# A change to a kernel

A Trainium2 kernel in Tile. Each change is traced through the code before it is run; then its result is given, and at the end why.

## The reference

~~~python
import jax, jax.numpy as jnp
from jax import lax
import numpy as np
D_MODEL = 1024
BATCH = 1
SEQ = 512
DEPTH = 1
GDN_HEADS = 8
GDN_DK = 128
GDN_DV = 128
GDN_CONV = 4
GDN_CHUNK = 64
FOX_HEADS = 8
FOX_DH = 128
FOX_BLOCK = 128
D_FF = 4 * D_MODEL
EPS = 1e-6
GDN_QK_W = GDN_HEADS * GDN_DK
GDN_V_W = GDN_HEADS * GDN_DV
FOX_W = FOX_HEADS * FOX_DH
IN_SPLITS = (GDN_QK_W, GDN_QK_W, GDN_V_W, GDN_V_W, GDN_HEADS, GDN_HEADS,
             FOX_W, FOX_W, FOX_W, FOX_HEADS, D_MODEL, D_MODEL)
N_IN = sum(IN_SPLITS)
kernel_name = "hybrid_gdn_fox_gated_merge_block"
def rmsnorm(x, g):
    xf = x.astype(jnp.float32)
    y = xf * lax.rsqrt(jnp.mean(xf * xf, axis=-1, keepdims=True) + EPS)
    return (y * g.astype(jnp.float32)).astype(x.dtype)
def l2norm(x):
    xf = x.astype(jnp.float32)
    return xf * lax.rsqrt(jnp.sum(xf * xf, axis=-1, keepdims=True) + EPS)
def to_heads(x, n_heads):
    b, t, w = x.shape
    return x.reshape(b, t, n_heads, w // n_heads).transpose(0, 2, 1, 3)
def causal_depthwise_conv(x, w):
    k_width = w.shape[0]
    t = x.shape[1]
    xp = jnp.pad(x, ((0, 0), (k_width - 1, 0), (0, 0)))
    y = xp[:, 0:t] * w[0]
    for i in range(1, k_width):
        y = y + xp[:, i:i + t] * w[i]
    return y
def gated_delta_rule_chunked(q, k, v, g, beta):
    b, h, t, dk = q.shape
    dv = v.shape[-1]
    c = GDN_CHUNK
    n = t // c
    q = q.reshape(b, h, n, c, dk)
    k = k.reshape(b, h, n, c, dk)
    v = v.reshape(b, h, n, c, dv)
    g = g.reshape(b, h, n, c)
    beta = beta.reshape(b, h, n, c)
    G = jnp.cumsum(g, axis=-1)
    diff = G[..., :, None] - G[..., None, :]
    tri_incl = jnp.tril(jnp.ones((c, c), dtype=bool))
    tri_strict = jnp.tril(jnp.ones((c, c), dtype=bool), -1)
    decay = jnp.where(tri_incl, jnp.exp(jnp.where(tri_incl, diff, 0.0)), 0.0)
    kk = jnp.einsum('bhncd,bhnsd->bhncs', k, k)
    a_mat = jnp.where(tri_strict, beta[..., None] * kk * decay, 0.0)
    eye = jnp.eye(c, dtype=jnp.float32)
    rhs = jnp.concatenate([v * beta[..., None], k * (beta * jnp.exp(G))[..., None]], axis=-1)
    a_full = jnp.broadcast_to(a_mat + eye, (b, h, n, c, c))
    sol = lax.linalg.triangular_solve(a_full, rhs, left_side=True, lower=True,
                                      unit_diagonal=True)
    value, k_cum = sol[..., :dv], sol[..., dv:]
    attn_intra = jnp.einsum('bhncd,bhnsd->bhncs', q, k) * decay
    q_dec = q * jnp.exp(G)[..., None]
    g_last = G[..., -1:]
    k_dec = k * jnp.exp(g_last - G)[..., None]
    chunk_decay = jnp.exp(g_last[..., 0])
    def step(s, inp):
        value_c, kcum_c, attn_c, qdec_c, kdec_c, dec_c = inp
        v_new = value_c - jnp.einsum('bhcd,bhde->bhce', kcum_c, s)
        o = (jnp.einsum('bhcd,bhde->bhce', qdec_c, s)
             + jnp.einsum('bhcs,bhse->bhce', attn_c, v_new))
        s = s * dec_c[..., None, None] + jnp.einsum('bhcd,bhce->bhde', kdec_c, v_new)
        return s, o
    xs = tuple(jnp.moveaxis(a, 2, 0) for a in (value, k_cum, attn_intra, q_dec, k_dec, chunk_decay))
    s0 = jnp.zeros((b, h, dk, dv), jnp.float32)
    _, o = lax.scan(step, s0, xs)
    return jnp.moveaxis(o, 0, 2).reshape(b, h, t, dv)
def forgetting_attention(q, k, v, log_f):
    t = q.shape[2]
    cum = jnp.cumsum(log_f, axis=-1)
    scale = FOX_DH ** -0.5
    outs = []
    for i in range(t // FOX_BLOCK):
        q0 = i * FOX_BLOCK
        q1 = q0 + FOX_BLOCK
        s = (jnp.einsum('bhqd,bhkd->bhqk', q[:, :, q0:q1], k[:, :, :q1]) * scale
             + cum[:, :, q0:q1, None] - cum[:, :, None, :q1])
        mask = (q0 + jnp.arange(FOX_BLOCK))[:, None] >= jnp.arange(q1)[None, :]
        p = jax.nn.softmax(jnp.where(mask, s, -jnp.inf), axis=-1)
        outs.append(jnp.einsum('bhqk,bhkd->bhqd', p, v[:, :, :q1]))
    return jnp.concatenate(outs, axis=2)
def setup_inputs(seed: int = 0) -> dict:
    key = jax.random.key(seed)
    ks = jax.random.split(key, 20)
    f32 = jnp.float32
    def nrm(k, shape, fan_in):
        return jax.random.normal(k, shape, f32) * (fan_in ** -0.5)
    def gain(k, shape):
        return 1.0 + 0.02 * jax.random.normal(k, shape, f32)
    dt = jnp.exp(jax.random.uniform(ks[5], (DEPTH, GDN_HEADS), f32,
                                    minval=float(np.log(1e-3)), maxval=float(np.log(1e-1))))
    return {
        "x": jax.random.normal(ks[0], (BATCH, SEQ, D_MODEL), f32),
        "norm_mix_g": gain(ks[1], (DEPTH, D_MODEL)),
        "w_in": nrm(ks[2], (DEPTH, D_MODEL, N_IN), D_MODEL),
        "gdn_conv_w": nrm(ks[3], (DEPTH, GDN_CONV, 2 * GDN_QK_W + GDN_V_W), GDN_CONV),
        "gdn_a_log": jnp.log(jax.random.uniform(ks[4], (DEPTH, GDN_HEADS), f32, minval=1.0, maxval=16.0)),
        "gdn_dt_bias": dt + jnp.log(-jnp.expm1(-dt)),
        "gdn_norm_g": gain(ks[6], (DEPTH, GDN_DV)),
        "fox_q_norm_g": gain(ks[7], (DEPTH, FOX_DH)),
        "fox_k_norm_g": gain(ks[8], (DEPTH, FOX_DH)),
        "fox_f_bias": jax.random.uniform(ks[9], (DEPTH, FOX_HEADS), f32, minval=2.0, maxval=6.0),
        "w_proj_gdn": nrm(ks[10], (DEPTH, GDN_V_W, D_MODEL), GDN_V_W),
        "w_proj_fox": nrm(ks[11], (DEPTH, FOX_W, D_MODEL), FOX_W),
        "w_out": nrm(ks[12], (DEPTH, D_MODEL, D_MODEL), D_MODEL),
        "norm_mlp_g": gain(ks[13], (DEPTH, D_MODEL)),
        "w_up": nrm(ks[14], (DEPTH, D_MODEL, D_FF), D_MODEL),
        "w_down": nrm(ks[15], (DEPTH, D_FF, D_MODEL), D_FF),
    }
def reference(x, norm_mix_g, w_in, gdn_conv_w, gdn_a_log, gdn_dt_bias, gdn_norm_g,
              fox_q_norm_g, fox_k_norm_g, fox_f_bias, w_proj_gdn, w_proj_fox, w_out,
              norm_mlp_g, w_up, w_down):
    f32 = jnp.float32
    b, t, _ = x.shape
    split_idx = [int(i) for i in np.cumsum(IN_SPLITS)[:-1]]
    for l in range(DEPTH):
        u = rmsnorm(x, norm_mix_g[l])
        proj = u @ w_in[l]
        (gq, gk, gv, gz, ga, gb, fq, fk, fv, ff, gate_a, gate_b) = jnp.split(proj, split_idx, axis=-1)
        qkv = jax.nn.silu(causal_depthwise_conv(jnp.concatenate([gq, gk, gv], axis=-1), gdn_conv_w[l]))
        cq, ck, cv = jnp.split(qkv, [GDN_QK_W, 2 * GDN_QK_W], axis=-1)
        qh = l2norm(to_heads(cq, GDN_HEADS)) * (GDN_DK ** -0.5)
        kh = l2norm(to_heads(ck, GDN_HEADS))
        vh = to_heads(cv, GDN_HEADS).astype(f32)
        beta = jax.nn.sigmoid(gb.astype(f32)).transpose(0, 2, 1)
        g = (-jnp.exp(gdn_a_log[l].astype(f32))
             * jax.nn.softplus(ga.astype(f32) + gdn_dt_bias[l].astype(f32))).transpose(0, 2, 1)
        o_a = gated_delta_rule_chunked(qh, kh, vh, g, beta).transpose(0, 2, 1, 3)
        z = gz.reshape(b, t, GDN_HEADS, GDN_DV).astype(f32)
        o_a = rmsnorm(o_a, gdn_norm_g[l]) * jax.nn.silu(z)
        y_a = o_a.reshape(b, t, GDN_V_W).astype(x.dtype) @ w_proj_gdn[l]
        fqh = rmsnorm(to_heads(fq, FOX_HEADS), fox_q_norm_g[l]).astype(f32)
        fkh = rmsnorm(to_heads(fk, FOX_HEADS), fox_k_norm_g[l]).astype(f32)
        fvh = to_heads(fv, FOX_HEADS).astype(f32)
        log_f = jax.nn.log_sigmoid(ff.astype(f32) + fox_f_bias[l].astype(f32)).transpose(0, 2, 1)
        o_b = forgetting_attention(fqh, fkh, fvh, log_f).transpose(0, 2, 1, 3)
        y_b = o_b.reshape(b, t, FOX_W).astype(x.dtype) @ w_proj_fox[l]
        merged = jax.nn.sigmoid(gate_a) * y_a + jax.nn.sigmoid(gate_b) * y_b
        h = x + merged @ w_out[l]
        hn = rmsnorm(h, norm_mlp_g[l])
        x = h + jnp.square(jax.nn.relu(hn @ w_up[l])) @ w_down[l]
    return x
_drawn_inputs = setup_inputs
def setup_inputs(seed=0):
    import zlib
    import numpy as np
    out = dict(_drawn_inputs(seed))
    spreads = {}
    factors = {'norm_mix_g': 4.378,
     'gdn_norm_g': 8.0,
     'fox_q_norm_g': 8.0,
     'fox_k_norm_g': 8.0,
     'norm_mlp_g': 12.158}
    for name, (base, spread) in spreads.items():
        noise = np.random.default_rng([zlib.crc32(name.encode()), seed]).standard_normal(out[name].shape)
        drawn = base * np.exp(spread * noise) if base else spread * noise
        out[name] = __import__('jax').numpy.asarray(drawn.astype(out[name].dtype))
    for name, factor in factors.items():
        out[name] = (out[name] * factor).astype(out[name].dtype)
    return out
~~~

## The kernel

This version passes the check below. Parts that the changes do not touch are left out, as marked.

~~~python
from contextlib import ExitStack
import concourse.bass as bass
import concourse.tile as tile
from concourse import mybir
from concourse.masks import (make_identity, make_lower_triangular, make_upper_triangular)
F32 = mybir.dt.float32
F32R = mybir.dt.float32r
AF = mybir.ActivationFunctionType
ALU = mybir.AluOpType
AX = mybir.AxisListType
PSUM = bass.MemoryType.PSUM
DRAM = bass.MemoryType.DRAM
P = 128
T = 512
D = 1024
KT = D // P
H = 8
NCH = T // P
EPS = 1e-6
NPG = 53
NACC = 12
NB21 = 2
LA_MLP = 3
LA_RAW_MLP = 5
PER_UNIT = 2
PIN = (400, 400, 0)
NMM = 3
NZX = 5
DC = 2
IN_AT = 6
LATE = 2
NFW = 2
NWARM = 10
NZ1 = 5
LA_NEW = 7
LA_RAW = 3
LA_SPLIT = 2
INV_STEP = (2500, 900)
def hybrid_block(tc, a, out):
    nc = tc.nc
    ctx = ExitStack()
    cp = ctx.enter_context(tc.tile_pool(name="cp", bufs=1))
    pgp = ctx.enter_context(tc.tile_pool(name="pgp", bufs=NPG))
    wraw = ctx.enter_context(tc.tile_pool(name="wraw", bufs=3))
    whl = ctx.enter_context(tc.tile_pool(name="whl", bufs=4))
    smp = ctx.enter_context(tc.tile_pool(name="smp", bufs=8))
    drp = ctx.enter_context(tc.tile_pool(name="drp", bufs=1, space=DRAM))
    mix = ExitStack()
    cm = mix.enter_context(tc.tile_pool(name="cm", bufs=1))
    rwp = mix.enter_context(tc.tile_pool(name="rwp", bufs=3))
    atp = mix.enter_context(tc.tile_pool(name="atp", bufs=1))
    sbp = mix.enter_context(tc.tile_pool(name="sbp", bufs=1))
    fxp = mix.enter_context(tc.tile_pool(name="fxp", bufs=2))
    swp = mix.enter_context(tc.tile_pool(name="swp", bufs=2))
    pmm = ctx.enter_context(tc.tile_pool(name="pmm", bufs=NMM, space=PSUM))
    psx = ExitStack()
    pat = psx.enter_context(tc.tile_pool(name="pat", bufs=8 - NMM, space=PSUM))
    n_names = [0]
    def nm(s):
        n_names[0] += 1
        return f"{s}_{n_names[0]}"
    TAGS = {"junk": 2, "proj": 4}
    TAGS_OF = {"relu": "proj", "z": "proj", "sg": "proj", "sq": "junk"}
    FOX_TAGS = ("bias", "p", "pTs")
    def page(dt=F32, s="pg"):
        if s in FOX_TAGS:
            return fxp.tile([P, T], dt, tag=s, name=nm(s))
        tag = TAGS_OF.get(s, s)
        if tag in TAGS:
            return pgp.tile([P, T], dt, tag=tag, name=nm(s), bufs=TAGS[tag])
        return pgp.tile([P, T], dt, tag="pg", name=nm(s))
    KEEP = ("ones", "ident", "c_norm_mlp_g", "ss_h", "r2_h")
    def const(shape, s, dt=F32):
        return (cp if s in KEEP else cm).tile(shape, dt, tag=s, name=s)
    def small(n, s="sm"):
        return smp.tile([P, n], F32, tag="sm", name=nm(s))
    mmfree = [f"mm{i}" for i in range(NMM)]
    def mmps(s="mm", keep=False):
        tag = mmfree.pop(0)
        t = pmm.tile([P, T], F32, tag=tag, name=nm(s), bufs=1)
        if keep:
            return t, tag
        mmfree.append(tag)
        return t
    def atps(s="at"):
        return pat.tile([P, T], F32, tag="at", name=nm(s))
    def v3(ap, n):
        return ap.rearrange("p (a b) -> p a b", a=n)
    def bc(ap, n):
        return ap.unsqueeze(2).to_broadcast(list(ap.shape) + [n])
    def cs(c):
        return slice(c * P, (c + 1) * P)
    mm = nc.tensor.matmul
    vec, act, pool = nc.vector, nc.scalar, nc.gpsimd
    def transposes(src, s):
        pt = atps(s)
        for c in range(NCH):
            nc.tensor.transpose(pt[:, cs(c)], src[:, cs(c)], ident)
        return pt
    tasks = []
    def tick():
        for t in list(tasks):
            try:
                next(t)
            except StopIteration:
                tasks.remove(t)
    def finish(*which):
        while any(t in tasks for t in which):
            tick()
    def start(gen):
        tasks.append(gen)
        return gen
    stores = []
    def store_late(dst, src):
        for _ in range(LATE):
            yield
        nc.sync.dma_start(dst, src)
# ... lines 118 to 120 left out
    NST = 7
    STREAM = [("P1", 0), ("P2", 0), ("P5", 0), ("P1", 1), ("P3", 0), ("P6", 0), ("P2", 1), ("P7", 0), ("P5", 1),
# ... lines 123 to 128 left out
    NC, NSUB = 4, 2
    ORDER = ("P1", "P2", "P5", "P3", "P6", "P7", "P4")
    MLP = [("w_o", 0, p, s_) for p, s_ in (("P1", 0), ("P2", 0), ("P1", 1), ("P2", 1))]
# ... lines 132 to 140 left out
    FACTOR = {"P1": (0, None), "P2": (3, None), "P5": (1, "P1"), "P6": (2, "P5"), "P3": (2, None), "P7": (1, "P3"),
# ... lines 142 to 146 left out
    LONE = [("P7", ("w_d", NC - 1, s_)) for s_ in range(NSUB)]
    begun = {}
    fresh = []
    def begin(n):
        nme, (w, c, s_) = seq[n]
        begun[n] = fresh[s_].tile([P, D], F32, tag="raw", name=nm("draw"))
        nc.sync.dma_start(begun[n], a[w][c, 1, s_])
    def load(n):
        nme, i = seq[n]
        if nme in FACTOR:
            w, c, s_ = i
            q, old = FACTOR[nme]
            if old is None:
                if w == "w_st":
                    raw = (swp if nme == "P1" else wraw).tile([P, D], F32, tag="raw", name=nm("sraw"))
                else:
                    raw = fresh[2 if nme == "P2" else s_].tile([P, D], F32, tag="raw", name=nm("draw"))
# ... lines 164 to 177 left out
        raw = wraw.tile([P, D], F32, tag="raw", name=nm("raw"))
# ... lines 179 to 182 left out
    def prefetch_raw(n):
        for m in range(pos[0], min(len(seq), n)):
            if m not in raws:
                load(m)
    def prefetch_new(n):
        for m in range(pos[0], min(len(seq), n)):
            if fresh and m not in raws and seq[m][0] in FACTOR and FACTOR[seq[m][0]][1] is None and seq[m][1][0] != "w_st":
                load(m)
            if seq[m] in LONE and m not in begun:
                begin(m)
    def prefetch_split(n):
        while len(units) < min(len(seq), n):
            raw, cuts = raws[len(units)]
            hi = whl.tile([P, D], F32R, tag="hi", name=nm("hi"))
# ... lines 197 to 203 left out
            lo = whl.tile([P, D], F32R, tag="lo", name=nm("lo"))
# ... lines 205 to 208 left out
    def unit(nme):
        n = pos[0]
        assert seq[n][0] == nme, (seq[n], nme)
        pos[0] += 1
        prefetch_split(n + 1 + LA_SPLIT)
        prefetch_raw(n + 1 + LA_RAW)
        prefetch_new(n + 1 + LA_NEW)
        return units[n]
    def dense(nme, rhi, rlo, cols=P):
        hi, lo = unit(nme)
        ps = mmps()
        o = ps[:cols, :]
        for k in range(KT):
            w = hi[:, k * cols:(k + 1) * cols]
            mm(o, w, rhi(k), start=(k == 0), stop=False)
            mm(o, w, rlo(k), start=False, stop=False)
        tick()
        for k in range(KT):
            mm(o, lo[:, k * cols:(k + 1) * cols], rhi(k), start=False, stop=(k == KT - 1))
        return ps
    def split(src, scale=None, dst=None):
        hi, lo = dst or (page(F32R, "hi")[:, :], page(F32R, "lo")[:, :])
        if scale is None:
            act.copy(hi, src)
            vec.tensor_tensor(lo, src, hi.bitcast(F32), op=ALU.subtract)
        else:
            act.activation(hi, src, AF.Copy, scale=scale)
            vec.scalar_tensor_tensor(lo, src, scale, hi.bitcast(F32),
                                     op0=ALU.mult, op1=ALU.subtract)
        return hi, lo
    ones = const([P, P], "ones")
    vec.memset(ones, 1.0)
    warm = const([P, 1], "warm")
    act.copy(warm, ones[:, 0:1])
    expo = const([P, 16], "expo")
    vec.memset(expo, -0.5)
    ident = const([P, P], "ident")
    make_identity(nc, ident)
    pw = atps("warm")
    for _ in range(NWARM):
        mm(pw[:, 0:P], ones, ones, start=True, stop=True)
    def small_in(name, shape, eng=None):
        t = const(shape, "c_" + name)
        (eng or nc.sync).dma_start(t, a[name])
        return t
    def small_row(name, n):
        t = const([P, n], "c_" + name)
        nc.sync.dma_start(t, a[name].partition_broadcast(P))
        return t
    mix_g = small_in("norm_mix_g", [P, KT], nc.gpsimd)
    xt = [page(s="x") for _ in range(KT)]
    for k in range(KT):
        nc.sync.dma_start(xt[k], a["xT"][k])
        if k < 2:
            prefetch_raw(2 + k)
# ... lines 264 to 268 left out
    gdn_g = small_in("gdn_norm_g", [P, 1])
    fq_g = small_in("fox_q_norm_g", [P, 1])
    fk_g = small_in("fox_k_norm_g", [P, 1])
    mlp_g = small_in("norm_mlp_g", [P, KT])
    upper = const([P, P], "upper")
    make_upper_triangular(nc, upper, diag=True)
    slow_ = const([P, P], "slow_")
    make_lower_triangular(nc, slow_, diag=False)
    slow = const([P, P], "slow", F32R)
    pool.tensor_copy(slow, slow_)
    blk_id = const([P, 32], "blk_id")
    for b in range(4):
        act.copy(blk_id[b * 32:(b + 1) * 32, :], ident[b * 32:(b + 1) * 32, b * 32:(b + 1) * 32])
    fqs = const([P, 1], "fqs")
    pool.tensor_scalar(fqs, fq_g, float(P) ** -0.5, None, op0=ALU.mult)
    def rsq(dst, src):
        pool.tensor_tensor(dst, src, expo[:, 0:src.shape[-1]], op=ALU.pow)
    def sumsq(sqs):
        pss = atps("ss")
        for c in range(NCH):
            mm(pss[:, c * 64:(c + 1) * 64], sqs[:, cs(c)], ones[:, 0:64], start=True, stop=True)
        return pss
    def inv_rms(pss, rs, rb):
        for c in range(NCH):
            vec.tensor_scalar(rs[:, c:c + 1], pss[:, c * 64:c * 64 + 1], 1.0 / D, EPS, op0=ALU.mult, op1=ALU.add)
        rsq(rs, rs)
        yield
        prb = atps("rb")
        for c in range(NCH):
            mm(prb[:, cs(c)], rs[:, c:c + 1].to_broadcast([P, P]), ident, start=True, stop=True)
        act.copy(rb, prb)
    uhi, ulo = [page(F32R, "uhi") for _ in range(KT)], [page(F32R, "ulo") for _ in range(KT)]
    rs = const([P, NCH], "rs")
    rb = const([P, T], "rb")
    def xh(k):
        return xs[k][0]
    def xl(k):
        return xs[k][1]
    def uh(k):
        return uhi[k][:, :]
    def ul(k):
        return ulo[k][:, :]
# ... lines 311 to 313 left out
    for pool_, tag, n in early:
        t = pool_.tile([P, n * T], F32R, tag=tag, name=nm("xs"))
# ... lines 316 to 336 left out
    def normalise():
        for k in range(KT):
            pool.tensor_tensor(xt[k], xt[k], rb, op=ALU.mult)
            split(xt[k], mix_g[:, k:k + 1], dst=(uh(k), ul(k)))
            nc.sync.dma_start(ud[k], xt[k])
            if k % 2:
                yield
    ud = drp.tile([KT, P, T], F32, tag="ud", name="ud")
# ... lines 345 to 348 left out
    def factors_u():
        lo, hi = slice(0, 256), slice(256, 512)
        for part in range(2):
            c = {}
            for k in (2 * part, 2 * part + 1, 2 * part + 4, 2 * part + 5):
                c[k] = page(s="ux")
                nc.sync.dma_start(c[k], ud[k])
            yield
            yield
# ... lines 358 to 360 left out
            for p in ("P5", "P7", "P6", "P3"):
                yield
                x = s1 if p == "P5" else s2
                for f in range(2):
                    k = 2 * part + f
                    o = slice(f * 256, f * 256 + 256)
                    in0, in1, op = {"P7": (c[k][:, lo], c[k][:, hi], ALU.subtract),
                                    "P5": (c[k][:, hi], c[k + 4][:, hi], ALU.subtract),
                                    "P6": (s1[:, o], c[k][:, lo], ALU.subtract),
                                    "P3": (c[k + 4][:, lo], s2[:, o], ALU.add)}[p]
                    vec.tensor_tensor(x[:, o], in0, in1, op=op)
                xh_, xl_ = split(x)
                for f in range(2):
                    o = slice(f * 256, f * 256 + 256)
                    uforms[p, 2 * part + f] = xh_[:, o], xl_[:, o]
    beta = const([P, NCH, H], "beta")
    gf = const([P, NCH, 16], "gf")
    ghi = const([P, NCH, 8], "ghi", F32R)
    glo = const([P, NCH, 8], "glo")
    kds = const([P, NCH, H], "kds")
    dec = const([P, NCH, H], "dec")
    nbe = const([P, NCH, H], "nbe")
    cc = const([P, NCH, H], "cc")
    rowd = drp.tile([3, NCH, H, P], F32, tag="rowd", name="rowd")
    def rowc(t):
        return t[:, :].unsqueeze(1).to_broadcast([P, NCH, H])
    def gates(ps):
        abT = page(s="abT")
        act.copy(abT[:64, :], ps[:64, :])
        yield from inv_rms(pss, rs, rb)
        start(normalise())
        yield
        pt = atps("abt")
        for c in range(NCH):
            mm(pt[:, c * 32:(c + 1) * 32], abT[:64, cs(c)], blk_id[0:64, :], start=True, stop=True)
        ab = const([P, NCH, 32], "ab")
        vec.tensor_tensor(ab, v3(pt[:, 0:NCH * 32], NCH), bc(rs[:, :], 32), op=ALU.mult)
        act.activation(beta, ab[:, :, 8:16], AF.Exp, scale=-1.0)
        aexp = const([P, H], "aexp")
        act.activation(aexp, alog, AF.Exp)
        yy = const([P, NCH, 16], "yy")
        vec.tensor_tensor(yy[:, :, 0:8], ab[:, :, 0:8], rowc(dtb), op=ALU.add)
# ... lines 403 to 405 left out
        vec.scalar_tensor_tensor(ee, yy, -1.0, yy, op0=ALU.mult, op1=ALU.min)
        act.activation(ee, ee, AF.Exp)
        yield
        vec.tensor_scalar(beta, beta, 1.0, None, op0=ALU.add)
        vec.reciprocal(beta, beta)
        zz = const([P, NCH, 16], "zz")
        vec.tensor_scalar(zz, ee, 2.0, None, op0=ALU.add)
        vec.reciprocal(zz, zz)
        vec.tensor_tensor(zz, zz, ee, op=ALU.mult)
        vec.tensor_tensor(ee, zz, zz, op=ALU.mult)
# ... lines 416 to 418 left out
            vec.scalar_tensor_tensor(pp, pp, 1.0 / k, ee, op0=ALU.add, op1=ALU.mult)
        vec.scalar_tensor_tensor(pp, pp, 1.0, zz, op0=ALU.add, op1=ALU.mult)
        vec.tensor_scalar(yy, yy, 0.0, None, op0=ALU.max)
        vec.scalar_tensor_tensor(gf, pp, 2.0, yy, op0=ALU.mult, op1=ALU.add)
        vec.scalar_tensor_tensor(gf[:, :, 0:8], gf[:, :, 0:8], -1.0, rowc(aexp), op0=ALU.mult, op1=ALU.mult)
        vec.tensor_scalar(gf[:, :, 8:16], gf[:, :, 8:16], -1.0, None, op0=ALU.mult)
        act.copy(ghi, gf[:, :, 0:8])
        vec.tensor_tensor(glo, gf[:, :, 0:8], ghi[:, :, :].bitcast(F32), op=ALU.subtract)
        yield
        pc = atps("cum")
        mm(pc[:, 0:64], upper, gf[:, :, :].rearrange("p a b -> p (a b)"), start=True, stop=True)
        mm(pc[:, 64:128], ones, gf[:, :, :].rearrange("p a b -> p (a b)"), start=True, stop=True)
        cum = const([P, NCH, 16], "cum")
        vec.tensor_copy(cum, v3(pc[:, 0:64], NCH))
        tot = const([P, NCH, 16], "tot")
        vec.tensor_copy(tot, v3(pc[:, 64:128], NCH))
        rows = const([P, 3, NCH, H], "rows")
        act.activation(rows[:, 0], cum[:, :, 0:8], AF.Exp)
        vec.tensor_copy(rows[:, 1], beta)
        vec.tensor_copy(cc[:, 0], cum[:, 0, 8:16])
        pre = const([P, NCH, H], "pre")
        vec.tensor_copy(pre[:, 1], tot[:, 0, 8:16])
        for c in range(2, NCH):
            vec.tensor_tensor(pre[:, c], pre[:, c - 1], tot[:, c - 1, 8:16], op=ALU.add)
        vec.tensor_tensor(cc[:, 1:], cum[:, 1:, 8:16], pre[:, 1:], op=ALU.add)
        vec.tensor_scalar(rows[:, 2], cc, -1.0, None, op0=ALU.mult)
        yield
        pt = atps("rowsT")
        nc.tensor.transpose(pt[:96, 0:P], rows[:, :, :, :].rearrange("p k c h -> p (k c h)"), ident)
        rowsT = const([96, P], "rowsT")
        vec.tensor_copy(rowsT, pt[:96, 0:P])
        nc.sync.dma_start(rowd[:, :, :, :].rearrange("k c h t -> (k c h) t"), rowsT)
        vec.tensor_tensor(kds, tot[:, :, 0:8], cum[:, :, 0:8], op=ALU.subtract)
        act.activation(kds, kds, AF.Exp)
        act.activation(dec, tot[:, :, 0:8], AF.Exp)
        vec.scalar_tensor_tensor(nbe, beta, -1.0, rows[:, 0], op0=ALU.mult, op1=ALU.mult)
    def row_tile(src, v=None):
        t = rwp.tile([P, T], F32, tag="row", name=nm("row"))
        nc.sync.dma_start(v3(t[:, :], NCH) if v else t, src)
        return t
    def row_page(kind, h):
        return row_tile(rowd[kind, :, h, :].partition_broadcast(P), True)
    G = 4
    NI = G * NCH
    B = 32
    ssqa = const([P, NCH, H], "ssqa")
    oad = drp.tile([H, P, T], F32, tag="oad", name="oad")
    zd = drp.tile([H, P, T], F32, tag="zd", name="zd")
    inverted = [False, False]
    obd = drp.tile([H, P, T], F32, tag="obd", name="obd")
    def uppers(shape=(P, NCH, P)):
        return upper[:, :].unsqueeze(1).to_broadcast(list(shape))
    def decays(g, box, after=None):
        while after is not None and after in tasks:
            yield
        hs = range(g * G, g * G + G)
        brs = {}
        for p in range(0, G, DC):
            pds = {}
            for h in hs[p:p + DC]:
                pds[h] = atps("D")
                for j, gg in enumerate((ghi[:, :, :].bitcast(F32), glo)):
                    gu = page(F32R, "gu")
                    pool.tensor_tensor(v3(gu[:, :], NCH), uppers(), bc(gg[:, :, h], P), op=ALU.mult)
                    mm(pds[h], slow, gu, start=(j == 0), stop=(j == 1))
                yield
            for h in hs[p:p + DC]:
                em = page(s="em")
                act.activation(em, pds[h], AF.Exp)
                box[h] = [em]
            yield
            for h in hs[p:p + DC]:
                em = box[h][0]
                pool.tensor_tensor(v3(em[:, :], NCH), v3(em[:, :], NCH), uppers(), op=ALU.mult)
                yield
        for h in hs:
            br = row_page(1, h)
            eb = page(s="eb")
            pool.tensor_tensor(eb, box[h][0], br, op=ALU.mult)
            box[h].append(eb)
            yield
    def project(h, j):
        ps = dense("w_gdn", uh, ul)
        cw = convw[:, h * 3 + j, :]
        y = page(s="conv")
        act.activation(y, ps, AF.Copy, scale=cw[:, 3:4])
        for i in (2, 1, 0):
            s = 3 - i
            vec.scalar_tensor_tensor(y[:, s:], ps[:, :T - s], cw[:, i:i + 1], y[:, s:],
                                     op0=ALU.mult, op1=ALU.add)
        act.activation(y, y, AF.Silu)
        return y
    def squares(src, sums):
        junk = page(s="junk")
        for c in range(NCH):
            act.activation(junk[:, cs(c)], src[:, cs(c)], AF.Square, accum_out=sums[:, c:c + 1])
    def head(h, AT, q, k, v, box, res):
        pk = transposes(k, "ktm")
        sk = small(20, "ssk")
        ss, r, r2, bv, kd = [sk[:, 4 * i:4 * i + 4] for i in range(5)]
        squares(pk, ss)
        vec.tensor_scalar(ss, ss, EPS, None, op0=ALU.add)
        rsq(r, ss)
        vec.tensor_tensor(r2, r, r, op=ALU.mult)
        vec.tensor_tensor(kd, r2, kds[:, :, h], op=ALU.mult)
        vec.tensor_tensor(bv, ss, r, op=ALU.mult)
        vec.tensor_tensor(bv, bv, beta[:, :, h], op=ALU.mult)
        kn = page(s="kn")
        vec.tensor_tensor(v3(kn[:, :], NCH), v3(pk[:, :], NCH), bc(kd, P), op=ALU.mult)
        yield
        pq = transposes(q, "qtm")
# ... lines 530 to 532 left out
        vb = page(s="vb")
        vec.tensor_tensor(v3(vb[:, :], NCH), v3(pv[:, :], NCH), bc(bv, P), op=ALU.mult)
        yield
        while len(box.get(h, ())) < 2:
            yield
        em, eb = box[h]
# ... lines 539 to 555 left out
        for kind, t in enumerate((k, q, kn, vb, am)):
            start(store_late(res[kind, :, :, hi_, :].rearrange("c p e -> p c e"), v3(t[:, :], NCH)))
    HB = B // 2
    x_id = const([P, B * HB], "x_id")
    def invert(AT, rest, ahead):
# ... lines 561 to 565 left out
        E_ = sbp.tile([P, B * B], F32, tag="sub", name=nm("E"))
        vec.transpose(E_[:, :].rearrange("p (c d i) -> p c d i", c=B, d=2),
                      dg[:, :].rearrange("p (i c) -> p c i", i=NI).unsqueeze(2).to_broadcast([P, B, 2, NI]))
        X_ = page(s="X")
# ... lines 570 to 574 left out
        for j in range(B - 1):
            r, n = B - 1 - j, j // 2 + 1
            tmp = smp.tile([P, 144], F32, tag="tmp", name=nm("tmp"), bufs=2)
# ... lines 578 to 588 left out
        XT = page(s="XT")
# ... lines 590 to 592 left out
        X2 = sbp.tile([P, NI, 64], F32, tag="sub", name=nm("X2"))
# ... lines 594 to 643 left out
    vec.transpose(x_id[:, :].rearrange("p (r c) -> p c r", c=HB),
                  blk_id[:, :].unsqueeze(2).to_broadcast([P, B, NI]))
    def fetch(g, hd, kind, c):
        t = page(s="hd")
        nc.sync.dma_start(v3(t[:, :], G), hd[kind, c])
        return [t[:, cs(i)] for i in range(G)]
    outs = []
    def gdn_out(g, c, om, junk):
        hs, s = slice(g * G, (g + 1) * G), cs(c)
# ... lines 653 to 664 left out
        pt = transposes(om, "omT")
        vec.scalar_tensor_tensor(z, pt, gdn_g, z, op0=ALU.mult, op1=ALU.mult)
        for _ in range(LATE):
            yield
        nc.sync.dma_start(oad[hs, :, s].rearrange("h p e -> p h e"), v3(z[:, :], G))
    def scan(g, AT, hd, got):
        st = None
        vs, kns, ams = got
        for c in range(NCH):
# ... lines 674 to 703 left out
            for i in range(G):
                if c > 0:
                    mm(po[:, cs(i)], qs[i], st[:, cs(i)], start=True, stop=False)
                mm(po[:, cs(i)], ams[i], vn[:, cs(i)], start=(c == 0), stop=True)
            om = page(s="om")
            act.copy(om, po)
            junk = page(s="junk")
            act.activation(junk, om, AF.Square)
            if c < NCH - 1:
# ... lines 713 to 715 left out
                qs, ams = fetch(g, hd, 1, c + 1), fetch(g, hd, 4, c + 1)
            outs.append(start(gdn_out(g, c, om, junk)))
            yield
    def group_chain(g, AT, hd, heads):
        while any(t in tasks for t in heads):
            yield
        got = []
        yield from invert(AT, INV_STEP[g], lambda: got.extend(fetch(g, hd, kind, 0) for kind in (3, 2, 4)))
        inverted[g] = True
        yield from scan(g, AT, hd, got)
    def gdn_group(g, box):
        AT = atp.tile([P, NI, P], F32, tag="AT", name=nm("AT"))
        hd = drp.tile([5, NCH, P, G, P], F32, tag=f"hd{g}", name=f"hd{g}")
        hts = []
        for i in range(G):
            h = g * G + i
            ys = []
            for j in range(3):
                ys.append(project(h, j))
                tick()
            hts.append(start(head(h, AT, *ys, box, hd)))
        return start(group_chain(g, AT, hd, hts))
    fq = []
    hold = [False]
    taken = [0]
    at = [0]
    rows_of = {}
    def bias_rows(n):
        if n < len(fq) and n not in rows_of:
            rows_of[n] = row_page(2, fq[n][0])
        return rows_of.get(n)
    def fox_worker(after=None):
        while after is not None and not inverted[after]:
            yield
        while taken[0] < H:
            if taken[0] >= len(fq) or hold[0]:
                yield
                continue
            h, qk, vt = fq[taken[0]]
            nr = bias_rows(taken[0])
            taken[0] += 1
            nd = page(s="nd")
            pool.affine_select(out=v3(nd[:, :], NCH), in_=v3(nr[:, :], NCH), compare_op=ALU.is_ge, fill=-1e30, base=0,
                               pattern=[[0, NCH], [-1, P]], channel_multiplier=1)
            sq = small(16, "fss")
            for half in range(2):
                junk = page(s="junk")
                act.activation(junk, qk[half], AF.Square)
                vec.tensor_reduce(sq[:, 4 * half:4 * half + 4], v3(junk[:, :], 4), axis=AX.X, op=ALU.add)
            vec.tensor_scalar(sq[:, 0:8], sq[:, 0:8], 1.0 / P, EPS, op0=ALU.mult, op1=ALU.add)
            rsq(sq[:, 8:16], sq[:, 0:8])
            for half in range(2):
                t = v3(qk[half][:, :], 4)
                pool.tensor_tensor(t, t, bc(sq[:, 8 + 4 * half:12 + 4 * half], P), op=ALU.mult)
            yield
            yield
            bias_rows(taken[0])
            ptq = atps("fqT")
            ptk = atps("fkT")
            for tb in range(NCH):
                t = qk[tb // 2]
                i = tb % 2
                nc.tensor.transpose(ptq[:, cs(tb)], t[:, cs(2 * i)], ident)
                nc.tensor.transpose(ptk[:, cs(tb)], t[:, cs(2 * i + 1)], ident)
            qT = page(s="fq")
            kT = page(s="fk")
            act.activation(qT, ptq, AF.Copy, scale=fqs)
# ... lines 783 to 860 left out
        def to(c, i, l, b, op=None):
            for f, x in enumerate(parts[c][1](i, l)):
                n = x.shape[-1]
                ps = bank[c, b][0][:, f * n:(f + 1) * n]
                if op is None:
                    act.copy(x, ps)
                else:
                    vec.tensor_tensor(x, x, ps, op=op)
# ... lines 869 to 909 left out
        def pages(i, l):
            if (i, l) not in ps:
                ps[i, l] = page(s="fqk")
            return [ps[i, l]]
        def done(l):
            h, v = (l0, l1)[l]
            x = [ps[i, l] for i in range(2)]
            if h is None:
                for j in range(2):
                    v[j].extend(x[tb // 2][:, tb % 2 * 256 + j * P:tb % 2 * 256 + (j + 1) * P] for tb in range(NCH))
            else:
                fq.append((h, x, v))
        return True, pages, done
    def gate_chunk(part, to):
        def pages(i, l):
            while len(to) < 4 * part + 4:
                to.append(page(s="gate"))
            return [x[:, i * 256:(i + 1) * 256] for x in to[4 * part + 2 * l:4 * part + 2 * l + 2]]
        def done(l):
            pass
        return False, pages, done
    gt = start(gates(fps[0]))
# ... lines 932 to 949 left out
    box = {}
# ... lines 951 to 964 left out
    def lst(ts_, j):
        return lambda k: ts_[k][j]
    oa = []
    def outputs_in():
        while at[0] < IN_AT or ch1 in tasks or any(t in tasks for t in (*outs, *fws, *stores)):
            yield
        for n in range(KT):
            act.activation(sga[n], sga[n], AF.Sigmoid)
            oa.append(split(row_tile(oad[n])))
            if n % 2:
                yield
    def outputs_in2():
        for n in range(KT):
            act.activation(mg[n], mg[n], AF.Sigmoid)
            obs.append(split(row_tile(obd[n])))
            yield
# ... lines 981 to 983 left out
    def merge_gdn():
        if ot in tasks:
            finish(*fws, ot)
        ps = dense("w_pg", lst(oa, 0), lst(oa, 1))
        n = len(ma)
        vec.tensor_tensor(sga[n], ps, sga[n], op=ALU.mult)
        ma.append(sga[n])
        tick()
# ... lines 992 to 1000 left out
    fresh[:] = [wraw, ctx.enter_context(tc.tile_pool(name="draw", bufs=3)),
                ctx.enter_context(tc.tile_pool(name="draw2", bufs=NB21))]
    accp = ctx.enter_context(tc.tile_pool(name="accp", bufs=NACC))
    def accpage(s):
        return accp.tile([P, T], F32, tag="acc", name=nm(s))
    def quarters(s):
        return [{(i, j): page(s=s) for j in range(2) for i in range(2)} for _ in range(NSUB)]
    def of_half(pg_, f):
        return pg_[:, f * 256:(f + 1) * 256]
    class Pinned:
        def __init__(self, eng, pinned):
            self.eng, self.pinned = eng, pinned
        def __getattr__(self, op):
            f = getattr(self.eng, op)
            return (lambda *args, **kw: tc.keep_in_program_order(f(*args, **kw))) if self.pinned[0] else f
# ... lines 1016 to 1018 left out
    SUMS = (("P5", "a"), ("P5", "b"), ("P6", "a"), ("P3", "a"), ("P3", "b"), ("P6", "b"), ("P7", "a"), ("P7", "b"),
            ("P4", "a"), ("P4", "b"))
    def form_task(q, res, p, s_, steps):
# ... lines 1022 to 1039 left out
        if "b" in steps:
# ... lines 1041 to 1043 left out
            res[p, s_] = hi, lo
    def forms_later(qs, res, steps, parts=range(NSUB), front=False):
        new = [(form_task, qs[s_], res, p, s_, st) for p, st in steps for s_ in parts]
        later[:] = new + later if front else later + new
    def cost(task):
        f, *args = task
        if f is count:
            return 0
        return 0 if f is form_task and args[2] in ("P1", "P2", "P4") and args[4] == "a" else 1
    def next_task():
        f, *args = later.pop(0)
        f(*args)
# ... lines 1056 to 1061 left out
        vec.tensor_tensor(sg, ps, sg, op=ALU.mult)
# ... lines 1063 to 1066 left out
        for _ in range(2 if n >= 4 else 0):
# ... lines 1068 to 1071 left out
    pq = ctx.enter_context(tc.tile_pool(name="pq", bufs=8 - NMM, space=PSUM))
    free = [(pq, f"pq{i}") for i in range(8 - NMM)] + [(pmm, tag) for tag in mmfree]
    def bank_new(s):
        pool_, tag = free.pop(0)
        return pool_.tile([P, T], F32, tag=tag, name=nm(s), bufs=1), (pool_, tag)
    def banks_back(key):
        free.extend(back for _, back in banks_of.pop(key))
    LAST = {"U": "P4", "V": "P3", "W": "P2", "X": "P4"}
    BANKS = {"P1": ("U", True), "P2": ("W", True), "P5": ("V", True), "P6": ("U", False), "P3": ("V", False),
# ... lines 1081 to 1086 left out
    def apart(w, c):
        return w == "w_o" or (w, c) == ("w_d", NC - 1)
    def banks(w, c, p, s_):
        b, first = ("X", True) if apart(w, c) and p == "P4" else BANKS[p]
        if first and s_ == 0:
            banks_of[w, c, b] = [bank_new("mlp"), bank_new("mlp")]
        gone = s_ == NSUB - 1 and p == ("P7" if b == "U" and apart(w, c) else LAST[b])
        return [t for t, _ in banks_of[w, c, b]], first, [(banks_back, (w, c, b))] if gone else []
    def tokens_product(c, p, s_, form, ps, first):
        whi, wlo = units[pos[0] - 1]
        shi, slo = form
        for t in range(2):
            for f in range(2):
                wh, wl = whi[:, f * T:(f + 1) * T], wlo[:, f * T:(f + 1) * T]
                k = slice(f * 256 + t * P, f * 256 + (t + 1) * P)
                last = s_ == NSUB - 1 and f == 1
                ppe.matmul(ps[t], shi[:, k], wh, start=first and s_ == 0 and f == 0, stop=False, skip_group_check=True)
                ppe.matmul(ps[t], slo[:, k], wh, start=False, stop=False, skip_group_check=True)
                ppe.matmul(ps[t], shi[:, k], wl, start=False, stop=last, skip_group_check=True)
    def add_task(acc, ps, op, by=None):
        if by is None:
            pvec.tensor_tensor(acc, acc, ps, op=op)
        else:
            pvec.scalar_tensor_tensor(acc, ps, by, acc, op0=ALU.mult, op1=ALU.add)
    def count(w, c, i, l, done):
        n = left[w, c, i, l] = left.get((w, c, i, l), 0) + 1
        if n == (1 if not apart(w, c) and (i, l) == (1, 0) else 2):
            done(i, l)
    def add_product(w, c, p, ps, done):
        add, sub = ALU.add, ALU.subtract
        for i, l, op in {"P1": [(0, 0, add)], "P2": [(0, 0, add)], "P5": [(1, 1, add)], "P3": [(0, 1, add)],
                         "P6": [(0, 1, sub)], "P7": [(1, 1, sub)] + ([(1, 0, add)] if apart(w, c) else []),
                         "P4": [(1, 0, add)]}[p]:
            for t in range(2):
                tb = 2 * i + t
                by = () if w == "w_o" else (r2_h[:, 1 if op == sub else 0, tb:tb + 1],)
                yield (add_task, accs[tb][l], ps[t], op) + by
            yield count, w, c, i, l, done
# ... lines 1125 to 1128 left out
    before = []
    ready = [2, 2]
    def h_done(i, l):
        before.append((turn_h, i, l))
    def squares_h(i, l):
        for t in range(2):
            junk = page(s="junk")
            pact.activation(junk, accs[2 * i + t][l], AF.Square, accum_out=ss_h[:, 2 * i + t, l:l + 1])
    def factor_h():
        r, m = r2_h[:, 0, :], r2_h[:, 1, :]
        pvec.tensor_tensor(r, ss_h[:, :, 0], ss_h[:, :, 1], op=ALU.add)
        pvec.tensor_scalar(r, r, 1.0 / D, EPS, op0=ALU.mult, op1=ALU.add)
        pvec.reciprocal(r, r)
        pvec.tensor_scalar(m, r, -1.0, None, op0=ALU.mult)
# ... lines 1143 to 1175 left out
    def blocks_product(c, p, s_, forms, ps, first):
        whi, wlo = units[pos[0] - 1]
        for j in range(2):
            for f in range(2):
                o = of_half(ps[s_], f)
                for part, wx in ((0, whi), (1, whi), (0, wlo)):
                    for kb in (2 * j, 2 * j + 1):
                        ppe.matmul(o, wx[:, (2 * kb + f) * P:(2 * kb + f + 1) * P], of_half(forms[j][part], kb % 2),
                                   start=first and f == 0 and part == 0 and wx is whi and kb == 0,
                                   stop=wx is wlo and kb == 3, skip_group_check=True)
    def give(i, l):
        for tb in (2 * i, 2 * i + 1):
            nc.sync.dma_start(out[tb][:, l * T:(l + 1) * T], accs[tb][l])
    MADE = {"P2": (("P1", "a"), ("P1", "b")), "P6": (("P2", "a"), ("P2", "b")), "P4": SUMS}
    evicted = []
    for k, (w, c, p, s_) in enumerate(MLP):
# ... lines 1192 to 1200 left out
        for m in new:
            hi, lo = whl.tile([P, D], F32R, tag="hi", name=nm("hi")), whl.tile([P, D], F32R, tag="lo", name=nm("lo"))
# ... lines 1203 to 1214 left out
        while any(k not in res for k in needs) or later and used + cost(later[0]) <= (3 if w == "w_o" else 3 if w == "w_u" and c == 0 else PER_UNIT):
# ... lines 1216 to 1242 left out
    def units(w):
        n = w.shape[1] // P
        return c(w.reshape(KT, P, n, P).transpose(2, 1, 0, 3).reshape(n, P, D))
# ... lines 1246 to 1274 left out
    def tokens_quarters(w):
        n = w.shape[0] // D
        wq = w.reshape(n, 2, 2, 2, P, 2, T)
        return c(np.stack([wq[:, :, j, :, :, l] for j, l in quarters], 1).transpose(0, 1, 2, 4, 3, 5)
                 .reshape(n, 4, 2, P, D))
# ... lines 1280 to 1293 left out
def kernel(**inputs):
# ... lines 1295 to 1299 left out
    aps = {n: nc.dram_tensor(n, v.shape, mybir.dt.from_np(v.dtype), kind="ExternalInput").ap()
           for n, v in arrays.items()}
    out = nc.dram_tensor("out", (NCH, P, D), F32, kind="ExternalOutput").ap()
# ... lines 1303 to 1307 left out
~~~

## The check

Each version is built for the chip and then run in the instruction-level simulator with its race detector on. The run must end, and the outputs must be finite and agree with the reference within bounds. A version can fail by a data race, a semaphore race, a deadlock, NaN or inf, wrong values, a read of memory that it has not written, or a refusal by the build. The simulator fills memory that was never written with NaN and refuses most reads of bytes that still belong to an earlier tile. Tile gives a tile its slot at its first write; tiles of one tag take their slots in the order in which the code first writes them, while other ready work may be reordered; a deadlock over slots is found when the kernel is built. The race detector takes semaphore waits and drains, with what follows from them, as order. Queue order serves between TensorE's matmuls and transposes, except in the row-tile case below; on another engine it does not order a compute instruction's write after an earlier compute instruction's read, whatever the distance. It also counts as data races, when nothing orders them, two engines on one PSUM bank and 32-partition quadrant, reads included; two matmuls from different row tiles of one tiling mode into one bank and quadrant; and two Pool instructions in which different Q7 cores both read or both write the same 16 partitions, the cores being counted from each operand's start partition. A wait on an engine's compute instruction covers its earlier compute instructions. Most reads of SBUF or PSUM bytes last written under another tensor's name are refused, padding included.

## Change 1, to the kernel above

~~~diff
--- before.py
+++ after.py
@@ -26,7 +26,7 @@
 PIN = (400, 400, 0)
 NMM = 3
 NZX = 5
-DC = 2
+DECAY_AT = (7, 1)
 IN_AT = 6
 LATE = 2
 NFW = 2
@@ -47,7 +47,7 @@
     drp = ctx.enter_context(tc.tile_pool(name="drp", bufs=1, space=DRAM))
     mix = ExitStack()
     cm = mix.enter_context(tc.tile_pool(name="cm", bufs=1))
-    rwp = mix.enter_context(tc.tile_pool(name="rwp", bufs=3))
+    rwp = mix.enter_context(tc.tile_pool(name="rwp", bufs=4))
     atp = mix.enter_context(tc.tile_pool(name="atp", bufs=1))
     sbp = mix.enter_context(tc.tile_pool(name="sbp", bufs=1))
     fxp = mix.enter_context(tc.tile_pool(name="fxp", bufs=2))
@@ -272,10 +272,6 @@
     mlp_g = small_in("norm_mlp_g", [P, KT])
     upper = const([P, P], "upper")
     make_upper_triangular(nc, upper, diag=True)
-    slow_ = const([P, P], "slow_")
-    make_lower_triangular(nc, slow_, diag=False)
-    slow = const([P, P], "slow", F32R)
-    pool.tensor_copy(slow, slow_)
     blk_id = const([P, 32], "blk_id")
     for b in range(4):
         act.copy(blk_id[b * 32:(b + 1) * 32, :], ident[b * 32:(b + 1) * 32, b * 32:(b + 1) * 32])
@@ -373,15 +369,15 @@
                 for f in range(2):
                     o = slice(f * 256, f * 256 + 256)
                     uforms[p, 2 * part + f] = xh_[:, o], xl_[:, o]
+    early_rows = [False]
     beta = const([P, NCH, H], "beta")
     gf = const([P, NCH, 16], "gf")
-    ghi = const([P, NCH, 8], "ghi", F32R)
-    glo = const([P, NCH, 8], "glo")
+    ngc = const([P, NCH, H], "ngc")
     kds = const([P, NCH, H], "kds")
     dec = const([P, NCH, H], "dec")
     nbe = const([P, NCH, H], "nbe")
     cc = const([P, NCH, H], "cc")
-    rowd = drp.tile([3, NCH, H, P], F32, tag="rowd", name="rowd")
+    rowd = drp.tile([4, NCH, H, P], F32, tag="rowd", name="rowd")
     def rowc(t):
         return t[:, :].unsqueeze(1).to_broadcast([P, NCH, H])
     def gates(ps):
@@ -422,8 +418,6 @@
         vec.scalar_tensor_tensor(gf, pp, 2.0, yy, op0=ALU.mult, op1=ALU.add)
         vec.scalar_tensor_tensor(gf[:, :, 0:8], gf[:, :, 0:8], -1.0, rowc(aexp), op0=ALU.mult, op1=ALU.mult)
         vec.tensor_scalar(gf[:, :, 8:16], gf[:, :, 8:16], -1.0, None, op0=ALU.mult)
-        act.copy(ghi, gf[:, :, 0:8])
-        vec.tensor_tensor(glo, gf[:, :, 0:8], ghi[:, :, :].bitcast(F32), op=ALU.subtract)
         yield
         pc = atps("cum")
         mm(pc[:, 0:64], upper, gf[:, :, :].rearrange("p a b -> p (a b)"), start=True, stop=True)
@@ -432,32 +426,41 @@
         vec.tensor_copy(cum, v3(pc[:, 0:64], NCH))
         tot = const([P, NCH, 16], "tot")
         vec.tensor_copy(tot, v3(pc[:, 64:128], NCH))
-        rows = const([P, 3, NCH, H], "rows")
+        rows = const([P, 4, NCH, H], "rows")
+        vec.tensor_copy(rows[:, 2], cum[:, :, 0:8])
         act.activation(rows[:, 0], cum[:, :, 0:8], AF.Exp)
         vec.tensor_copy(rows[:, 1], beta)
+        pt = atps("rowsT")
+        nc.tensor.transpose(pt[:96, 0:P], rows[:, 0:3, :, :].rearrange("p k c h -> p (k c h)"), ident)
+        rowsT = const([96, P], "rowsT")
+        vec.tensor_copy(rowsT, pt[:96, 0:P])
+        nc.gpsimd.dma_start(rowd[0:3, :, :, :].rearrange("k c h t -> (k c h) t"), rowsT)
+        vec.tensor_scalar(ngc, cum[:, :, 0:8], -1.0, None, op0=ALU.mult)
+        yield
+        early_rows[0] = True
         vec.tensor_copy(cc[:, 0], cum[:, 0, 8:16])
         pre = const([P, NCH, H], "pre")
         vec.tensor_copy(pre[:, 1], tot[:, 0, 8:16])
         for c in range(2, NCH):
             vec.tensor_tensor(pre[:, c], pre[:, c - 1], tot[:, c - 1, 8:16], op=ALU.add)
         vec.tensor_tensor(cc[:, 1:], cum[:, 1:, 8:16], pre[:, 1:], op=ALU.add)
-        vec.tensor_scalar(rows[:, 2], cc, -1.0, None, op0=ALU.mult)
-        yield
-        pt = atps("rowsT")
-        nc.tensor.transpose(pt[:96, 0:P], rows[:, :, :, :].rearrange("p k c h -> p (k c h)"), ident)
-        rowsT = const([96, P], "rowsT")
-        vec.tensor_copy(rowsT, pt[:96, 0:P])
-        nc.sync.dma_start(rowd[:, :, :, :].rearrange("k c h t -> (k c h) t"), rowsT)
+        vec.tensor_scalar(rows[:, 3], cc, -1.0, None, op0=ALU.mult)
         vec.tensor_tensor(kds, tot[:, :, 0:8], cum[:, :, 0:8], op=ALU.subtract)
         act.activation(kds, kds, AF.Exp)
         act.activation(dec, tot[:, :, 0:8], AF.Exp)
         vec.scalar_tensor_tensor(nbe, beta, -1.0, rows[:, 0], op0=ALU.mult, op1=ALU.mult)
-    def row_tile(src, v=None):
+        yield
+        pt = atps("rowsT")
+        nc.tensor.transpose(pt[:32, 0:P], rows[:, 3, :, :].rearrange("p c h -> p (c h)"), ident)
+        rowsF = const([32, P], "rowsF")
+        vec.tensor_copy(rowsF, pt[:32, 0:P])
+        nc.sync.dma_start(rowd[3, :, :, :].rearrange("c h t -> (c h) t"), rowsF)
+    def row_tile(src, v=None, eng=None):
         t = rwp.tile([P, T], F32, tag="row", name=nm("row"))
-        nc.sync.dma_start(v3(t[:, :], NCH) if v else t, src)
+        (eng or nc.sync).dma_start(v3(t[:, :], NCH) if v else t, src)
         return t
-    def row_page(kind, h):
-        return row_tile(rowd[kind, :, h, :].partition_broadcast(P), True)
+    def row_page(kind, h, eng=None):
+        return row_tile(rowd[kind, :, h, :].partition_broadcast(P), True, eng)
     G = 4
     NI = G * NCH
     B = 32
@@ -466,36 +469,30 @@
     zd = drp.tile([H, P, T], F32, tag="zd", name="zd")
     inverted = [False, False]
     obd = drp.tile([H, P, T], F32, tag="obd", name="obd")
-    def uppers(shape=(P, NCH, P)):
-        return upper[:, :].unsqueeze(1).to_broadcast(list(shape))
     def decays(g, box, after=None):
-        while after is not None and after in tasks:
+        while after is not None and after in tasks and not (after is gt and early_rows[0]):
             yield
         hs = range(g * G, g * G + G)
-        brs = {}
-        for p in range(0, G, DC):
-            pds = {}
-            for h in hs[p:p + DC]:
-                pds[h] = atps("D")
-                for j, gg in enumerate((ghi[:, :, :].bitcast(F32), glo)):
-                    gu = page(F32R, "gu")
-                    pool.tensor_tensor(v3(gu[:, :], NCH), uppers(), bc(gg[:, :, h], P), op=ALU.mult)
-                    mm(pds[h], slow, gu, start=(j == 0), stop=(j == 1))
-                yield
-            for h in hs[p:p + DC]:
-                em = page(s="em")
-                act.activation(em, pds[h], AF.Exp)
-                box[h] = [em]
-            yield
-            for h in hs[p:p + DC]:
-                em = box[h][0]
-                pool.tensor_tensor(v3(em[:, :], NCH), v3(em[:, :], NCH), uppers(), op=ALU.mult)
-                yield
+        rs_ = {}
+        def rows_in(h):
+            if h < g * G + G:
+                eng = nc.gpsimd if g == 0 and h < 2 else nc.sync
+                rs_[h] = row_page(2, h, eng), row_page(1, h, eng)
+        rows_in(hs[0])
+        for _ in range(DECAY_AT[g]):
+            yield
         for h in hs:
-            br = row_page(1, h)
+            rg, br = rs_[h]
+            rows_in(h + 1)
+            em = page(s="em")
+            pool.affine_select(out=v3(em[:, :], NCH), in_=v3(rg[:, :], NCH), compare_op=ALU.is_ge, fill=-1e30, base=0,
+                               pattern=[[0, NCH], [1, P]], channel_multiplier=-1)
+            yield
+            for c in range(NCH):
+                act.activation(em[:, cs(c)], em[:, cs(c)], AF.Exp, bias=ngc[:, c, h:h + 1])
             eb = page(s="eb")
-            pool.tensor_tensor(eb, box[h][0], br, op=ALU.mult)
-            box[h].append(eb)
+            pool.tensor_tensor(eb, em, br, op=ALU.mult)
+            box[h] = [em, eb]
             yield
     def project(h, j):
         ps = dense("w_gdn", uh, ul)
@@ -742,7 +739,7 @@
     rows_of = {}
     def bias_rows(n):
         if n < len(fq) and n not in rows_of:
-            rows_of[n] = row_page(2, fq[n][0])
+            rows_of[n] = row_page(3, fq[n][0])
         return rows_of.get(n)
     def fox_worker(after=None):
         while after is not None and not inverted[after]:
~~~

### Trace

1. The hunks, in diff order.
   - `DC` goes and `DECAY_AT = (7, 1)` arrives.
   - `rwp` goes from 3 to 4 bufs (2 KiB a slot).
   - Constants `slow_` and `slow` go.
   - `early_rows` and `ngc` [128,4,8] are added, `ghi`/`glo` go, and `rowd` grows to 4 kinds.
   - `gates`: the split of `gf` is removed. `rows` gets 4 kinds: kind 2 is the GDN cumulative gate, kind 3 the fox bias. There are two transposes (96 rows, 32 rows), two DMAs and a new tile `rowsF`.
   - `row_tile`/`row_page` take an engine.
   - `decays` is rewritten: row DMA, `affine_select`, Exp with bias, then multiply. It no longer uses PSUM, `uppers` or `gu`.
   - `bias_rows` reads kind 3.

2. Is the new decay the same function? Old: `mm(pds[h], slow, gu)` gives at (s, t) the sum over k of slow[k,s]·upper[k,t]·g[k], that is s < k ≤ t, hence G_t − G_s. New: `rg` holds G_t in every partition, and `bias=ngc[:, c, h:h + 1]` holds −G_s for partition s.
   - The select value is `t − p` from pattern `[1, P]` and multiplier −1. At p=0 all 128 columns are kept. At p=64, t=63 gives −1 and is filled, while t=64 gives 0 and is kept. At p=127 only t=127 stays.
   - That is the old `uppers()` mask. Pattern `[0, NCH]` repeats it for each chunk.

3. Can the fill or the large G make NaN, or cost accuracy? The Trainium skill's ScalarE page gives func(scale·in + bias) as a single fused multiply-add. A fill of −1e30 plus a finite bias goes to the low saturation of exp, which is 0.
   - On the diagonal both copies come from the same `cum` value, so G_t − G_t is 0 and exp is 1.
   - For large |G| the subtraction carries the fp32 rounding of `cum`. The reference also forms `G[..., :, None] - G[..., None, :]` in fp32, and `kds` already subtracts the same cumulated values. The size is an ulp of G, small beside ordinary error. Nothing here produces a non-finite or gross value.

4. Who writes each byte of `rows` and `rowd` before it is read?
   - `rows[:, 2]`, `[:, 0]` and `[:, 1]` are written before the first transpose. That one takes `rows[:, 0:3]`, 3·4·8 = 96 columns, into `pt[:96, 0:128]`.
   - `rowsT` [96,128] goes whole into `rowd[0:3]`.
   - `rows[:, 3]` is written from the complete `cc`: chunk 0 by copy, chunks 1–3 through `pre[:, 1:]`. It is then transposed as 32 columns into `pt[:32]` and goes through `rowsF` to `rowd[3]`.
   - Kind order: 0 exp(G), 1 beta, 2 G, 3 −cc. `decays` reads 2 and 1, and `bias_rows` reads 3. Whether left-out lines read kind 2 is not visible.

5. Does the early release let `decays` read too soon? `early_rows[0] = True` comes after the `yield` that follows both the `rowd[0:3]` DMA and the `ngc` write. So `rows_in` traces its reads later than the writes, and Tile orders the load after the store, even with both on the GpSimd queue. That matters because the DMA page says one queue does not order dependent DMAs; the semaphore that Tile adds does. `gt` is a closure variable bound at `gt = start(gates(fps[0]))`. A generator started afterwards finds it. Should `gt` already have left `tasks`, the rows are written too.

6. Do `kds`, `dec` and `nbe` move later than their readers?
   - Old `gates` wrote them in the step after its fifth yield (one in `inv_rms`, then four printed). New: the fifth yield follows `ngc`, and the three are written in the step after it. The step index is unchanged.
   - Only `rowd[3]` is one step later. Its reader needs `fq` to be non-empty; the exact gap lies in left-out lines, but it costs a single tick.

7. Row slots: can four slots lock? For h=0: `rows_in(0)` takes slots 1 and 2. After 7 yields, `rows_in(1)` takes 3 and 4. `affine_select` for h=0 follows in the same step and reads slot 1; after the yield, `eb` reads slot 2.
   - h=1: `rows_in(2)` wants two slots, and both are released by reads traced earlier.
   - h=3: `rows_in(4)` is skipped for g=0, since 4 < 4 is false. The same holds for g=1 at 8.

8. What if a fox row sits between? Between decay steps at most `br` of h, `rg` and `br` of h+1 are unread, plus one prefetched fox row: 4.
   - At the next `rows_in`, with `br` of h already read by `eb`, the live ones are the fox row, `rg'` and `br'`. `rg''` gets the fourth slot and `br''` queues.
   - Does the reader that frees it depend on `br''`? The `em'` select needs `rg'`, already loaded, and a `pg` page; it does not read `br''`. The next `pg` writers traced before it use rows already placed. So `rg'` frees and `br''` lands. No cycle is seen in the printed lines. Rows taken in `head` would be in left-out lines.

9. Pages and banks. Old `decays` used `gu` twice plus `em` and `eb` per head, and "D" banks; new uses only `em` and `eb`. Box 0 used to fill after 11 yields; it now fills after 7 + 1, and g=1 after 1 + 1. Heads wait on `len(box.get(h, ())) < 2`, and `box[h] = [em, eb]` satisfies that at once. The extra "at" tile in `gates` is copied out directly. Pressure falls.

10. Operand legality.
    - Pool touches only SBUF here (`rg`, `em`, `br`, `eb`), all starting at partition 0, so each Q7 core stays on its own 16 partitions.
    - Exp is in place on the same elements of `em`, with a [128,1] fp32 bias in SBUF.
    - The GpSimd DMA does no transpose, so SWDGE may issue it. Its broadcast repeats only the source; the destination names each byte once.
    - Cross-engine hazards (Pool writes `em`, ACT rewrites it, Pool reads it) carry Tile's semaphores.

11. Removed names: `slow`, `ghi`, `glo`, `uppers` and `DC` have no remaining use in the printed lines; the left-out lines cannot be checked. Space: +2048 for the row slot, +512 `rowsF`, about +256 for `ngc` and `rows`, against −1024 for `slow_`/`slow` and −256 for `ghi`/`glo`. That is roughly +1.5 KiB, and the total cannot be formed.

12. Weighing: the mask and the sign agree with the old product, every new row is written before its read, and the four row slots turn over. The riskiest new access is the early read of `rowd[2]`, closed by `early_rows[0] = True` standing after the DMA and its yield. Residual risks are the row-slot order against unseen users and the SBUF total. The forecast is that the version passes.

Verdict before the run: it passes the check (chance of passing: 82 in 100).

### Result

The version passed the check.

## Why change 1 passed

A near version produced NaN or inf:

~~~text
NonfiniteError: dt.float32@row_93_612_set:[[512, 128], [1, 128]]_acted has 4376 nonfinite elements, 26.708984375%
~~~

From that version to this one:

~~~diff
--- before.py
+++ after.py
@@ -486,9 +486,9 @@
             rows_in(h + 1)
             em = page(s="em")
+            pool.affine_select(out=v3(em[:, :], NCH), in_=v3(rg[:, :], NCH), compare_op=ALU.is_ge, fill=-1e30, base=0,
+                               pattern=[[0, NCH], [1, P]], channel_multiplier=-1)
+            yield
             for c in range(NCH):
-                act.activation(em[:, cs(c)], rg[:, cs(c)], AF.Exp, bias=ngc[:, c, h:h + 1])
-            yield
-            pool.affine_select(out=v3(em[:, :], NCH), in_=v3(em[:, :], NCH), compare_op=ALU.is_ge, fill=0.0, base=0,
-                               pattern=[[0, NCH], [1, P]], channel_multiplier=-1)
+                act.activation(em[:, cs(c)], em[:, cs(c)], AF.Exp, bias=ngc[:, c, h:h + 1])
             eb = page(s="eb")
             pool.tensor_tensor(eb, em, br, op=ALU.mult)
~~~

The risky place is the half of each 128×128 block with column t before partition s. `rg` holds G_t and `ngc` holds −G_s. The gate g is never positive, so G falls along a chunk and G_t − G_s is positive there. It can exceed about 88, where fp32 exp overflows.

The passing version runs `pool.affine_select(... fill=-1e30 ...)` before `act.activation(em[:, cs(c)], em[:, cs(c)], AF.Exp, bias=ngc[:, c, h:h + 1])`. Those entries therefore reach Exp as about −1e30 and come out finite; kept entries have an exponent of at most zero.

The near version applied Exp to the raw `rg[:, cs(c)]` and put `fill=0.0` over the result afterwards. The message names a `row` operand with pattern `[[512, 128], [1, 128]]`, which is one `rg[:, cs(c)]`, and the suffix `_acted`. It counts 4376 of 16384 elements, 26.7%. The half with t < s has 8128, so overflow in its more distant pairs fits; that this is the exact set is likely, not printed.

The deciding rule is from the message and code: a nonfinite activation result is refused where it arises, though a later select would overwrite it. The replaced kernel formed s < k ≤ t sums by matmul, which are zero for t < s, so its Exp had no positive exponent.

On a chip. No chip run of this version is shown, and a pass in the simulator leaves that open.

The trace in hindsight. The forecast was right. Step 2 gave the mask and step 3 its effect, that the fill precedes Exp, but neither said that unmasked G_t − G_s is positive and overflows for t < s; the main risk was closed only in part.

Step 3 is false in "goes to the low saturation of exp": on the ScalarE tables page low saturation serves exponents below the first binade; −1e30 has a large exponent, so its sign's high saturation applies.

Step 6 is false in "Only `rowd[3]` is one step later": `pre` and `cc`, with the −cc row made from it, were written before the fifth yield and are now written after it, also one step later. No reader of `cc` outside `gates` is printed, and the pass shows that the shift did no harm.

Step 9 is false in "Box 0 used to fill after 11 yields": each pair of heads took 2 + 1 + 2 = 5, two pairs 10, and `eb` for head 0 followed at once.

The byte sum in step 11 recounts to 1536. Steps 4, 6, 8 and 11 leaned on left-out lines; the pass settles the row slots, space and removed names.

To carry over. When a decay from masked matmul sums becomes exp of a row plus a bias, check the sign of the exponent in the discarded half, and that the mask is applied before the Exp.
